# A change to a kernel

A Trainium2 kernel in raw Bass. Each change is traced through the code before it is run; then its result is given, and at the end why.

## The inputs

From the reference program:

~~~python
D_MODEL = 1024
BATCH = 1
SEQ = 256
DEPTH = 1
MEM_LEN = 256
HEAD_DIM = 64
LRU_WIDTH = D_MODEL // 2
LRU_BLOCKS = 8
LRU_BLOCK_W = LRU_WIDTH // LRU_BLOCKS
CONV_W = 4
LRU_C = 8.0
MOBA_HEADS = 4
MOBA_WIDTH = MOBA_HEADS * HEAD_DIM
MOBA_BLOCK = 256
MOBA_TOPK = 3
Q_CHUNK = 128
MEM_HEADS = 4
MEM_WIDTH = MEM_HEADS * HEAD_DIM
MIX_WIDTH = LRU_WIDTH + MOBA_WIDTH + MEM_WIDTH
IN_WIDTH = 2 * LRU_WIDTH + 3 * MOBA_WIDTH + MEM_WIDTH
D_FF = ((8 * D_MODEL // 3 + 127) // 128) * 128
NORM_EPS = 1e-6
DEPTH_2 = 2
CONV_DIM = 512
CONV_WIDTH = 3
NSA_HEADS = 8
NSA_GROUPS = 2
HEADS_PER_GROUP = NSA_HEADS // NSA_GROUPS
ROT_DIM = HEAD_DIM // 4
ROPE_THETA = 500000.0
CMP_BLOCK = 32
CMP_STRIDE = 16
CMP_HIDDEN = 256
SLC_BLOCK = 64
N_SELECT = 16
WINDOW = 512
MEM_HEAD_DIM = 128
D_FF_2 = 2816
Q_BLOCK = 128
EPS = 1e-6
NEG = -1e30
BIG = 1e30
MIX_IN = 3 * CONV_DIM + NSA_HEADS * HEAD_DIM + 6 * NSA_GROUPS * HEAD_DIM + 3 * NSA_HEADS + MEM_HEADS * MEM_HEAD_DIM + 3 * D_MODEL
def setup_inputs(seed=0):
    out = dict(first_inputs(seed))
    for name, value in second_inputs(seed + 1).items():
        if name != "x":
            out[name + "_2"] = value
    return out
def setup_inputs(seed=0):
    import zlib
    import numpy as np
    out = dict(_drawn_inputs(seed))
    spreads = {}
    factors = {'ffn1_norm': 3.093,
     'mix_norm': 3.153,
     'mem_norm': 8.0,
     'lru_a_b': 55.08,
     'lru_x_b': 46.236,
     'moba_q_norm': 8.0,
     'moba_k_norm': 8.0,
     'mem_q_norm': 8.0,
     'mem_k_norm': 8.0,
     'ffn2_norm': 10.843,
     'mem_norm_2': 39.869,
     'cmp_pos_k_2': 64.0,
     'cmp_k_b1_2': 200.0,
     'cmp_v_b1_2': 200.0,
     'lru_conv_b': 4.967,
     'ffn1_norm_pre_2': 38.467,
     'ffn1_norm_post_2': 55.275,
     'mix_norm_post_2': 30.786,
     'cmp_pos_v_2': 8.0,
     'cmp_k_w1_2': 8.0,
     'cmp_k_w2_2': 8.0,
     'cmp_v_w1_2': 8.0,
     'cmp_v_w2_2': 8.0,
     'w_branch_nsa_2': 6.361,
     'ffn2_norm_pre_2': 44.349,
     'ffn2_norm_post_2': 64.0,
     'conv_w_2': 4.635,
     'w_branch_conv_2': 4.719}
    for name, (base, spread) in spreads.items():
        noise = np.random.default_rng([zlib.crc32(name.encode()), seed]).standard_normal(out[name].shape)
        drawn = base * np.exp(spread * noise) if base else spread * noise
        out[name] = __import__('jax').numpy.asarray(drawn.astype(out[name].dtype))
    for name, factor in factors.items():
        out[name] = (out[name] * factor).astype(out[name].dtype)
    return out
~~~

## The kernel

This version passes the check below. Parts that the changes do not touch are left out, as marked.

~~~python
from contextlib import ExitStack
import numpy as np
import concourse.bass as bass
from concourse import mybir
F32 = mybir.dt.float32
F32R = mybir.dt.float32r
I32 = mybir.dt.int32
ALU = mybir.AluOpType
ACT = mybir.ActivationFunctionType
AX_X = mybir.AxisListType.X
P = 128
T = 256
TT = T // P
D = 1024
# ... lines 15 to 22 left out
HD = 64
# ... lines 24 to 38 left out
RING = 3
CHUNK = 256
CHUNKS = D_FF // CHUNK
FFN_UNITS = 3 * CHUNKS
# ... lines 43 to 45 left out
B1_FFN2 = B1_OUT + 4
B1_UNITS = B1_FFN2 + FFN_UNITS
L_FFN1 = 0
# ... lines 49 to 54 left out
L_OUT = L_BR + 6
L_FFN2 = L_OUT + 4
L_UNITS = L_FFN2 + FFN_UNITS
UNITS = B1_UNITS + LAYERS * L_UNITS
F1_MEM, F1_LRU_X, F1_QK, F1_GATE, F1_VC, F1_MEMQ, F1_FILLS = 0, 2, 4, 6, 10, 12, 15
# ... lines 60 to 62 left out
F_CMP, F_HID, F_ROT, F_KCVC, F_FILLS = (22, 27), (26, 31), (23, 25, 28, 30), 33, 42
# ... lines 64 to 84 left out
    at = 0
# ... lines 86 to 98 left out
    def __init__(self, layer=None):
        self.layer = layer
    def at(self, first, per_layer, k):
        return k if self.layer is None else self.layer * per_layer + (first + k)
# ... lines 103 to 115 left out
class Steps:
    def __init__(self, eng, sem, first, per_layer):
        self.eng, self.sem, self.totals = eng, sem, (first, per_layer)
    def enter(self, sec):
        self.sec, self.n = sec, 0
# ... lines 121 to 124 left out
    def after(self, value):
        self.eng.wait_ge(self.sem, value)
    def link(self, ins):
        self.after(self.mark(ins))
    def leave(self):
        want = self.totals[0 if self.sec.layer is None else 1]
        assert self.n == want, (self.n, self.totals)
class Job:
    def __init__(self, q, k, v, bias, scale, keys, causal, m, row, tile, first, last, factor=None):
        self.q, self.k, self.v, self.bias, self.scale = q, k, v, bias, scale
        self.keys, self.causal, self.m, self.row = keys, causal, m, row
        self.tile, self.first, self.last, self.factor = tile, first, last, factor
# ... lines 137 to 149 left out
def build(nc, stream, b1_params, l_params, post_in, x_in, mem1_in, mem2_in, pos_in, const_in, alibi_in, out):
    with ExitStack() as ctx:
# ... lines 152 to 164 left out
        x = new("x", [P, TT, D])
        r_scaled = room(8192)
        xs = place("xs", [P, TT, D], r_scaled)
# ... lines 168 to 173 left out
        post = new("post", [P, D])
# ... lines 175 to 179 left out
        mem_in = place("mem_in", [P, TT, D], r_big)
# ... lines 181 to 229 left out
        hT_last = [place(f"hT_last_{part}", [P, 2, T], r_pT + 2048 * n, F32R) for n, part in enumerate(("hi", "lo"))]
# ... lines 231 to 245 left out
        rstd = new("rstd", [P, 32])
# ... lines 247 to 263 left out
        ident = cst("ident")
# ... lines 265 to 270 left out
        def sem(name):
            return ctx.enter_context(nc.semaphore(name))
        landed = [sem(f"landed{s}") for s in range(RING)]
        hi_ready, lo_ready, unit_used = sem("hi_ready"), sem("lo_ready"), sem("unit_used")
        ident_loaded, x_loaded, mem_loaded = sem("ident_loaded"), [sem(f"x_loaded{i}") for i in range(TT)], sem("mem_loaded")
        tables_loaded, half_set = sem("tables_loaded"), sem("half_set")
        sq_ready, pow_asked, pow_ready = sem("sq_ready"), sem("pow_asked"), sem("pow_ready")
# ... lines 278 to 290 stand in the diff
        values_done, tile_hi, tile_lo = sem("values_done"), sem("tile_hi"), sem("tile_lo")
        trig_asked, trig_ready = sem("trig_asked"), sem("trig_ready")
        dve_step, pool_step = sem("dve_step"), sem("pool_step")
# ... lines 294 to 316 left out
        def jobs_of(sec):
            if sec.layer is None:
# ... lines 319 to 367 left out
        def tile_bank(sec, t):
            if sec.layer is None:
# ... lines 370 to 373 left out
        def tile_dst(sec, t):
            if sec.layer is None:
# ... lines 376 to 387 left out
            else:
                eng.wait_ge(sum1_ready, sec.at(2, 2, r // 2 + 1))
        def cols(c):
# ... lines 391 to 396 stand in the diff
            return (b1p if sec.layer is None else lp)("g_x")[:, KD * (k - k // 2):KD * (k - k // 2) + KD]
        def br_bank(w, k):
            if (w, k) == (1, 1):
# ... lines 400 to 402 left out
        def _(sp):
# ... lines 404 to 406 left out
            def load_turns(first, end):
                with sp.Fori(0, (end - first) // RING) as trip:
                    for n in range(first, first + RING):
                        load(n, trip)
            for i in range(TT):
                sp.dma_start(x[:, i, :], x_in[P * i:P * i + P, :]).then_inc(x_loaded[i], 16)
# ... lines 413 to 417 left out
            for layer in range(LAYERS):
                base = B1_UNITS + layer * L_UNITS
                turns = (base + 1 - at) // RING
                load_turns(at, at + RING * turns)
                at += RING * turns
                sp.dma_start(params[:, 0:LP_N], l_params[layer]).then_inc(params_loaded, 16)
            turns = (UNITS - at) // RING
            load_turns(at, at + RING * turns)
            for n in range(at + RING * turns, UNITS):
                load(n)
            for i in range(TT):
                for c in range(2):
                    sp.wait_ge(x_ready, 12 * (1 + LAYERS) - 3 + 2 * i + c)
                    sp.dma_start(out[P * i:P * i + P, cols(c)], x[:, i, cols(c)]).then_inc(stored, 16)
            sp.wait_ge(stored, 64)
        @block.gpsimd
        def _(pool):
# ... lines 435 to 437 left out
            def root(sec, k, place):
                pool.wait_ge(pow_asked, sec.at(*POWS, k + 1))
                nc.gpsimd.tensor_tensor(place(rstd), place(var), place(neg_half), ALU.pow).then_inc(pow_ready, 1)
# ... lines 441 to 454 left out
            step.link(nc.gpsimd.tensor_scalar(lam_t[:, 3, :], lam_t[:, 1, :], 2.0, None, ALU.add))
# ... lines 456 to 459 left out
            for odd in (15, 13, 11, 9, 7, 5, 3):
                step.link(nc.gpsimd.tensor_scalar(lam_t[:, 5, :], lam_t[:, 5, :], 1.0 / odd, None, ALU.add))
                step.link(nc.gpsimd.tensor_tensor(lam_t[:, 5, :], lam_t[:, 5, :], lam_t[:, 4, :], ALU.mult))
            step.link(nc.gpsimd.tensor_scalar(lam_t[:, 5, :], lam_t[:, 5, :], 1.0, 2.0, ALU.add, ALU.mult))
            step.link(nc.gpsimd.tensor_tensor(lam_t[:, 5, :], lam_t[:, 5, :], lam_t[:, 3, :], ALU.mult))
            step.link(nc.gpsimd.tensor_tensor(lam_t[:, 2, :], lam_t[:, 5, :], lam_t[:, 2, :], ALU.add))
# ... lines 466 to 475 left out
        def _(act):
# ... lines 477 to 481 left out
            def high_piece(sec, n, begin, end):
                s = sec.slot(n)
                if begin == 0:
                    act.wait_ge(unit_used, sec.unit(n - RING + 1))
                    act.wait_ge(landed[s], sec.landed(n))
                nc.scalar.activation(hi[:, s, begin:end], raw[:, s, begin:end], ACT.Copy).then_inc(hi_ready if end == UNIT else hi_piece, 1)
            def load_post(sec, r):
                act.dma_start(post, post_in[bass.ds(sec.layer * 3 + r, 1)].to_broadcast([P, D])).then_inc(post_loaded, 16)
            def x_squares(sec, r, i):
                for c in range(2):
                    if sec.layer is None and r == -1:
                        act.wait_ge(x_loaded[i], 16)
                    else:
                        act.wait_ge(x_ready, sec.at(12, 12, 4 * r + 2 * i + c + 1))
                    nc.scalar.activation(xs[:, i, cols(c)], x[:, i, cols(c)], ACT.Square,
                                         accum_out=sums[:, 2 * i + c:2 * i + c + 1]).then_inc(sq_ready, 1)
            def x_high(sec, k, turns=range(4)):
                gain = x_gain(sec, k)
                for r in turns:
                    act.wait_ge(xT_ready, sec.at(16, 16, 4 * k + r + 1))
                    for c in range(2):
# ... lines 503 to 508 stand in the diff
                nc.scalar.activation(norm_row, work[:, 2, 0:T], ACT.Copy, scale=ROOT_D).then_inc(row_ready, 1)
            def mem_high(sec, r, gain):
                act.wait_ge(xT_ready, sec.at(16, 16, 4 + r + 1))
# ... lines 512 to 515 left out
                ins.then_inc(xhi_ready, 1)
            def ffn(sec, u0, k, begin=None, mem_gain=None, more=True):
                c0 = sec.at(2 * CHUNKS, 2 * CHUNKS, k * CHUNKS)
                def silu(j):
                    act.wait_ge(scaled_ready, c0 + j + 1)
                    nc.scalar.activation(silu_a, silu_a, ACT.Silu).then_inc(silu_ready, 1)
                def high_h(j, n, trip=0):
                    act.wait_ge(h_ready, c0 + j + 1)
                    if n is not None:
                        act.wait_ge(unit_used, sec.unit(n + 1) + trip * RING)
                    nc.scalar.activation(hT_hi.rearrange("p f t -> p (f t)"), h_sb, ACT.Copy).then_inc(hThi_ready, 1)
                split_high(sec, u0 + 2)
                row_out(sec, k)
                split_high(sec, u0 + 3)
                silu(0)
                high_h(0, None)
                split_high(sec, u0 + 4)
                if begin:
                    begin()
                with act.Fori(1, CHUNKS - 1) as j:
                    split_high(sec, u0 + 2, j)
                    silu(j)
                    split_high(sec, u0 + 3, j)
                    high_h(j, u0 + 1, j)
                    split_high(sec, u0 + 4, j)
                last = CHUNKS - 1
                split_high(sec, u0 + 2 + 3 * last)
                silu(last)
                if mem_gain is not None:
                    mem_high(sec, 0, mem_gain)
                    mem_high(sec, 1, mem_gain)
                act.wait_ge(h_ready, c0 + last + 1)
                nc.scalar.activation(hT_last[0].rearrange("p f t -> p (f t)"), h_sb, ACT.Copy).then_inc(hThi_ready, 1)
                if more:
                    split_high(sec, u0 + FFN_UNITS)
# ... lines 551 to 558 stand in the diff
            def by_unit(sec, f, n, trip=0):
                act.wait_ge(unit_used, sec.unit(n + 1) + trip * RING)
                return work[:, f % 3, :]
# ... lines 562 to 584 left out
            act.dma_start(ident, const_in[:, 0:P]).then_inc(ident_loaded, 16)
# ... lines 586 to 599 left out
            def mem_squares(sec):
                act.wait_ge(mem_loaded, sec.at(16, 16, 16))
                for i in range(TT):
                    nc.scalar.activation(xs[:, i, :], mem_in[:, i, :], ACT.Square, accum_out=sums[:, i:i + 1]).then_inc(sq_ready, 1)
            ffn(sec, B1_FFN1, 0, lambda: mem_squares(sec), b1p("g_mem"))
# ... lines 605 to 672 left out
            act.wait_ge(evac_done, F1_FILLS)
# ... lines 674 to 678 left out
            split_high(sec, B1_FFN2)
            split_high(sec, B1_FFN2 + 1)
# ... lines 681 to 687 left out
            ffn(sec, B1_FFN2, 1, angles)
            split_high(sec, B1_UNITS + 1)
            for layer in range(LAYERS):
# ... lines 691 to 697 left out
                ffn(sec, L_FFN1, 0, lambda: mem_squares(sec), lp("g_mem"))
                for i in range(TT):
                    post_sums(sec, 0, L_MEM - 1, i)
# ... lines 701 to 718 left out
                for c in range(2):
                    for g in range(GROUPS):
                        part = bank[HD * g:HD * g + HD, T * c:T * c + T]
                        nc.scalar.activation(cmp_src[c][0:HD, g, :], part, ACT.Copy)
                        ins = nc.scalar.activation(cmp_src[c][HD:P, g, 0:T - 1], part[:, 1:T], ACT.Copy)
# ... lines 724 to 780 left out
                for p in range(len(jobs) // 2):
# ... lines 782 to 787 left out
                    for w, begin, end in merge_parts(p):
                        high_piece(sec, L_MERGE[w] + 2, P * begin, P * end)
                        if end == 2 * KD:
# ... lines 791 to 800 left out
                act.wait_ge(evac_done, sec.fill(F_FILLS))
# ... lines 802 to 810 left out
                    split_high(sec, L_BR + w + 2)
                for c in range(4):
                    act.wait_ge(merged_ready, layer * 4 + c + 1)
# ... lines 814 to 831 stand in the diff
            def split_low(sec, n, trip=0):
                s = sec.slot(n)
                dve.wait_ge(hi_ready, sec.unit(n + 1) + trip * RING)
                nc.vector.tensor_tensor(lo[:, s, :], raw[:, s, :], hi[:, s, :].bitcast(F32), ALU.subtract).then_inc(lo_ready, 1)
            def low_piece(sec, n, begin, end, count):
                s = sec.slot(n)
                if end == UNIT:
# ... lines 839 to 841 left out
                ins = nc.vector.tensor_tensor(lo[:, s, begin:end], raw[:, s, begin:end], hi[:, s, begin:end].bitcast(F32), ALU.subtract)
                if end == UNIT:
                    ins.then_inc(lo_ready, 1)
            def ask_root(c, parts, eps):
                nc.vector.tensor_scalar(var[:, c:c + 1], parts[:, 0:1], parts[:, 1:2], eps, ALU.add, ALU.add).then_inc(pow_asked, 1)
            def root_ready(sec, p):
                dve.wait_ge(pow_ready, sec.at(*POWS, p + 1))
            def x_scaled(sec, p, i):
                dve.wait_ge(x_ready, sec.at(12, 12, 2 * i + 2))
                dve.wait_ge(sq_ready, sec.at(14, 14, 6 + 2 * i + 2))
                ask_root(i, sums[:, 2 * i:2 * i + 2], D * EPS)
                root_ready(sec, p)
                nc.vector.tensor_scalar(xs[:, i, :], x[:, i, :], rstd[:, i:i + 1], ROOT_D, ALU.mult, ALU.mult).then_inc(xs_ready, 1)
            def norm_spread(sec, k, p):
                dve.wait_ge(sq_ready, sec.at(14, 14, (4, 14)[k]))
                parts = sums[:, 0:2 * TT].rearrange("p (i c) -> p i c", c=2)
                nc.vector.scalar_tensor_tensor(var[:, 0:TT], parts[:, :, 0], D * EPS, parts[:, :, 1], ALU.add, ALU.add).then_inc(pow_asked, 1)
                root_ready(sec, p)
                nc.vector.tensor_copy(spread, rstd[:, 0:TT].unsqueeze(2).to_broadcast([P, TT, P])).then_inc(spread_ready, 1)
                if sec.layer is None:
                    return step.mark(nc.vector.tensor_scalar(half_rstd, rstd[:, 0:TT], 0.5 * ROOT_D, None, ALU.mult))
                return step.mark(nc.vector.tensor_scalar(norm_eps, var[:, 0:TT], EPS, None, ALU.mult))
            def x_aside(sec, r):
                gain = x_gain(sec, 0)
                dve.wait_ge(xT_ready, r + 1)
                for kt in (2 * r, 2 * r + 1):
                    ins = nc.vector.tensor_scalar(xT_hi[:, kt, :], turned_bank(0, r)[:, T * (kt % 2):T * (kt % 2) + T], gain[:, kt:kt + 1],
                                                  None, ALU.mult)
                ins.then_inc(xhi_aside, 1)
            def x_low(sec, k, aside=()):
                gain = x_gain(sec, k)
                for r in range(4):
                    dve.wait_ge(xhi_ready, sec.at(16, 16, 4 * k + r + 1))
                    if r in aside:
                        dve.wait_ge(xhi_aside, aside.index(r) + 1)
                    for c in range(2):
                        kt = 2 * r + c
                        ins = nc.vector.scalar_tensor_tensor(xT_lo[:, kt, :], turned_bank(k, r)[:, T * c:T * c + T], gain[:, kt:kt + 1],
                                                             xT_hi[:, kt, :].bitcast(F32), ALU.mult, ALU.subtract)
                    ins.then_inc(xlo_ready, 1)
            def mem_scaled(sec, p):
                dve.wait_ge(sq_ready, sec.at(14, 14, 6))
                nc.vector.tensor_scalar(var[:, 4:4 + TT], sums[:, 0:TT], D * EPS, None, ALU.add).then_inc(pow_asked, 1)
                root_ready(sec, p)
                for i in range(TT):
                    nc.vector.tensor_scalar(xs[:, i, :], mem_in[:, i, :], rstd[:, 4 + i:5 + i], ROOT_D, ALU.mult,
                                            ALU.mult).then_inc(xs_ready, 1)
            def mem_low(sec, r, gain):
                dve.wait_ge(xhi_ready, sec.at(16, 16, 4 + r + 1))
# ... lines 891 to 895 left out
            def ffn(sec, u0, k, begin=None, mem_gain=None, more=True):
                c0 = sec.at(2 * CHUNKS, 2 * CHUNKS, k * CHUNKS)
                def scaled_a(j, n, trip=0):
                    dve.wait_ge(unit_used, sec.unit(n + 1) + trip * RING)
                    wait(dve, h_ready, c0 + j)
                    nc.vector.tensor_tensor(silu_a.rearrange("p (c t) -> p c t", c=2), work[:, 0, :].rearrange("p (c t) -> p c t", c=2),
                                            norm_row.unsqueeze(1).to_broadcast([P, 2, T]), ALU.mult).then_inc(scaled_ready, 1)
                def gated(j, n, trip=0):
                    dve.wait_ge(silu_ready, c0 + j + 1)
                    dve.wait_ge(unit_used, sec.unit(n + 1) + trip * RING)
                    wait(dve, hTlo_ready, c0 + j)
                    nc.vector.tensor_tensor(h_sb, silu_a, work[:, 1, :], ALU.mult).then_inc(h_ready, 1)
                def low_h(j, high, low):
                    dve.wait_ge(hThi_ready, c0 + j + 1)
                    nc.vector.tensor_tensor(low.rearrange("p f t -> p (f t)"), h_sb,
                                            high.rearrange("p f t -> p (f t)").bitcast(F32), ALU.subtract).then_inc(hTlo_ready, 1)
                split_low(sec, u0 + 2)
                dve.wait_ge(row_ready, sec.at(*ROWS, k + 1))
                scaled_a(0, u0)
                split_low(sec, u0 + 3)
                gated(0, u0 + 1)
                low_h(0, hT_hi, hT_lo)
                split_low(sec, u0 + 4)
                if begin:
                    begin()
                with dve.Fori(1, CHUNKS - 1) as j:
                    scaled_a(j, u0 - 1, j)
                    split_low(sec, u0 + 2, j)
                    gated(j, u0, j)
                    split_low(sec, u0 + 3, j)
                    low_h(j, hT_hi, hT_lo)
                    split_low(sec, u0 + 4, j)
                last = CHUNKS - 1
                scaled_a(last, u0 - 1 + 3 * last)
                split_low(sec, u0 + 2 + 3 * last)
                gated(last, u0 + 3 * last)
                if mem_gain is not None:
                    mem_low(sec, 0, mem_gain)
                    mem_low(sec, 1, mem_gain)
                low_h(last, *hT_last)
                if more:
                    split_low(sec, u0 + FFN_UNITS)
                if mem_gain is not None:
                    mem_low(sec, 2, mem_gain)
                    mem_low(sec, 3, mem_gain)
            def residual(sec, r, n, i, scale):
                for c in range(2):
                    sums_ready(dve, sec, r, n, i, c)
                    nc.vector.scalar_tensor_tensor(x[:, i, cols(c)], acc[:, 2 * i + c, :], scale or half_rstd[:, i:i + 1], x[:, i, cols(c)], ALU.mult,
                                                   ALU.add).then_inc(x_ready, 1)
            def post_residual(sec, r, p, scale, i, eps):
                scaled = []
                for c in range(2):
                    dve.wait_ge(ysq_ready, sec.at(0, 12, 4 * r + 2 * i + c + 1))
                    if c == 1:
                        ask_root(2 + i, ysums[:, 2 * i:2 * i + 2], eps)
                    elif i == 0:
                        dve.wait_ge(post_loaded, sec.at(0, 48, 16 * (r + 1)))
# ... lines 954 to 963 stand in the diff
                for i in range(TT):
                    w = job.width(i)
                    nc.vector.tensor_tensor_reduce(
                        out=prob[:, n % 2, i, 0:w], in0=score_bank(n)[:, T * i:T * i + w], in1=job.bias(i, w),
                        scale=-job.scale, scalar=BIG, op0=ALU.add, op1=ALU.min,
                        accum_out=soft[:, n % 2, 0, i:i + 1]).then_inc(scored, 1)
            def normalise(sec, n, job):
                dve.wait_ge(exp_ready, sec.at(2 * JOBS[0], 2 * JOBS[1], 2 * n + 2))
                step.link(nc.vector.reciprocal(soft[:, n % 2, 2, :], soft[:, n % 2, 1, :]))
                for i in range(TT):
                    p = prob[:, n % 2, i, 0:job.width(i)]
                    if job.factor is None:
# ... lines 976 to 993 left out
            step.after(norm_spread(sec, 0, 0))
            def begin():
# ... lines 996 to 1000 left out
            ffn(sec, B1_FFN1, 0, begin, b1p("g_mem"))
# ... lines 1002 to 1010 left out
            def head_roots(first, n, scratch=squares):
                for i in range(TT):
                    part, square = heads1[:, i, first:first + n, :], scratch[:, i, 0:n, :]
                    ins = nc.vector.tensor_tensor(square, part, part, ALU.mult)
# ... lines 1015 to 1018 left out
                nc.vector.tensor_scalar(head_sums(var, first, n), head_sums(sums, first, n), 1.0 / HD, EPS, ALU.mult,
                                        ALU.add).then_inc(pow_asked, 1)
            def head_scaled(p, first, n):
                root_ready(sec, p)
                for i in range(TT):
                    part = heads1[:, i, first:first + n, :]
                    ins = nc.vector.tensor_tensor(part, part, rstd[:, 16 * i + first:16 * i + first + n].unsqueeze(2).to_broadcast([P, n, HD]),
# ... lines 1026 to 1028 left out
            for half in range(2):
                split_low(sec, B1_LRU_X + half + 3)
                dve.wait_ge(evac_done, F1_LRU_X + half + 1)
                step.after(pads)
                for tap in range(CONV_W):
                    for c in (2 * half, 2 * half + 1):
                        shifted = lru_in[:, c, tap:tap + T]
                        if tap == 0:
                            m = step.mark(nc.vector.tensor_scalar(lru_xb[:, c, :], shifted, conv_w[:, c, 0:1],
                                                                  b1p("conv_b")[:, c:c + 1], ALU.mult, ALU.add))
                            continue
                        step.after(m - 1 + c % 2 if tap == 1 or c % 2 == 0 else m)
                        ins = nc.vector.scalar_tensor_tensor(lru_xb[:, c, :], shifted, conv_w[:, c, tap:tap + 1],
                                                             lru_xb[:, c, :], ALU.mult, ALU.add)
# ... lines 1043 to 1053 left out
            def lru_product(c):
# ... lines 1055 to 1058 left out
                ins = nc.vector.scalar_tensor_tensor(lru_m[:, c, :], lru_y[:, c, :], 1.0, lru_m[:, c, :], ALU.add, ALU.mult)
# ... lines 1060 to 1098 left out
            step.after(xi)
            step.link(nc.vector.tensor_tensor(lru_xb, lru_xb, lru_r, ALU.mult))
            for c in range(LRU_TILES):
                ins = nc.vector.tensor_tensor_scan(lru_m[:, c, :], lru_a[:, c, :], lru_xb[:, c, :], 0.0, ALU.mult, ALU.add)
# ... lines 1103 to 1110 left out
            split_low(sec, B1_FFN2)
            for i in range(TT):
                residual(sec, 1, B1_FFN2 - 1, i, 1.0)
            x_low(sec, 3)
            split_low(sec, B1_FFN2 + 1)
            step.after(norm_spread(sec, 1, 7))
            def angles():
# ... lines 1118 to 1130 left out
                nc.vector.tensor_scalar(angle[:, 4, :], angle[:, 3, :], -1.0, PI / 2, ALU.mult, ALU.add).then_inc(trig_asked, 1)
# ... lines 1132 to 1135 left out
            for layer in range(LAYERS):
# ... lines 1137 to 1160 left out
                def conv_tile(c):
                    for tap in range(CONV2_W):
# ... lines 1163 to 1165 left out
                        else:
                            step.link(nc.vector.scalar_tensor_tensor(conv_y[:, c, :], shifted, conv_w[:, c, tap:tap + 1],
                                                                     conv_y[:, c, :], ALU.mult, ALU.add))
# ... lines 1169 to 1176 left out
                for c, name in enumerate(("pos_k", "pos_v")):
                    for g in range(GROUPS):
                        base = cmp_src[c][:, g, :]
                        windows = bass.AP(base.tensor, base.offset, [base.ap[0], [2, CMP_PAIRS], [CMP_STRIDE, N_CMP]])
                        ins = nc.vector.tensor_tensor(cmp_x[c][:, :, g, :], windows,
                                                      lp(name).unsqueeze(2).to_broadcast([P, CMP_PAIRS, N_CMP]), ALU.add)
# ... lines 1183 to 1204 left out
                nc.vector.tensor_tensor(t2, rope_t[:, 2], rope_t[:, 3], ALU.add).then_inc(rot_ready, 1)
# ... lines 1206 to 1213 left out
                def merge_low(p):
                    for w, begin, end in merge_parts(p):
                        low_piece(sec, L_MERGE[w] + 2, P * begin, P * end, w - 4 + 1)
# ... lines 1217 to 1243 left out
                for w in range(6):
# ... lines 1245 to 1253 left out
                    for k in range(2):
# ... lines 1255 to 1261 left out
                        if b == 0:
                            nc.vector.tensor_tensor(merged[:, c, :], bank, g, ALU.mult).then_inc(br_read, 1)
                            continue
# ... lines 1265 to 1267 left out
                        if b == 2:
                            step.after(partial[2 * half + k])
                        ins = nc.vector.tensor_tensor(merged[:, c, :], merged[:, c, :], t, ALU.add)
# ... lines 1271 to 1278 left out
                for i in range(TT):
                    post_residual(sec, 1, 6 + i, 1.0, i, D * EPS)
                x_low(sec, 3)
                split_low(sec, L_FFN2 + 1)
                step.after(norm_spread(sec, 1, 8))
                ffn(sec, L_FFN2, 1, more=layer + 1 < LAYERS)
# ... lines 1285 to 1288 left out
        def _(pe):
# ... lines 1290 to 1295 left out
            def rows_half(sec, n, half, i, dst, a_hi, a_lo, first=0, ready=None):
                s = sec.slot(n)
                for q in range(4):
                    kt = 4 * half + q
                    if ready:
                        ready(kt)
# ... lines 1302 to 1317 left out
            def channel_steps(sec, bank, n, a, begin=0, end=2 * KD):
                s = sec.slot(n)
                for at in range(begin, end):
                    c, kt = divmod(at, KD)
                    w = slice(P * at, P * at + P)
# ... lines 1323 to 1329 stand in the diff
                    for c in range(2):
                        for kt in kts:
                            at = P * (KD * c + kt)
                            last = nc.tensor.matmul(work[:, part, T * c:T * c + T], w[:, s, at:at + P], a[:, kt, :],
                                                    start=(turn, c, kt) == (0, 0, 0), stop=(turn, c, kt) == (2, 1, KD - 1))
                    return last
                def norm_turned():
                    pe.wait_ge(spread_ready, sec.at(*ROWS, k + 1))
                    for i in range(TT):
                        last = nc.tensor.transpose(work[:, 2, P * i:P * i + P], spread[:, i, :], ident)
                    last.then_inc(spread_turned, 1)
                for parts in ((0, 1),) if together else ((0,), (1,)):
# ... lines 1342 to 1347 stand in the diff
                                    pe.wait_ge(xhi_aside, r // 2 + 1)
                            for part in parts:
                                part_products(part, turn, (2 * r, 2 * r + 1))
                for part in range(2):
                    if part == 1:
                        norm_turned()
                    parts_ready(sec, n + part)
                    part_products(part, 2, range(KD)).then_inc(unit_used, 1)
            def channels(sec, n, f, trip=0, a=(xT_hi, xT_lo), begin=0, end=2 * KD):
                if begin == 0:
                    bank_free(sec, f, trip)
                    parts_ready(sec, n, trip)
                last = channel_steps(sec, work[:, f % 3, :], n, a, begin, end)
                if end == 2 * KD:
                    last.then_inc(unit_used, 1)
            def transposes(sec, f, src):
                bank_free(sec, f)
                for c in range(2):
                    for i in range(TT):
                        last = nc.tensor.transpose(work[:, f % 3, T * c + P * i:T * c + P * i + P], src(c, i), ident)
                last.then_inc(small_ready, 1)
# ... lines 1369 to 1396 stand in the diff
                if r >= 2:
                    pe.wait_ge(xlo_ready, sec.at(16, 16, 4 + r - 1))
                for c in range(2):
                    for i in range(TT):
                        at = T * c + P * i
                        last = nc.tensor.transpose(work[:, 2 + r % 2, at:at + P], xs[:, i, P * (2 * r + c):P * (2 * r + c) + P], ident)
# ... lines 1403 to 1409 stand in the diff
                        pe.wait_ge((scaled_ready, h_ready)[part], c0 + j)
                        parts_ready(sec, n + part, trip)
                        channel_steps(sec, work[:, part, :], n + part, (xT_hi, xT_lo)).then_inc(unit_used, 1)
                def out_tile(n, i, h, first=False, final=False):
                    s = sec.slot(n)
                    for c in range(2):
                        for f in range(2):
                            w = slice(D * f + 512 * c, D * f + 512 * c + 512)
                            last = product(acc[:, 2 * i + c, :], h[0][:, f, P * i:P * i + P], h[1][:, f, P * i:P * i + P],
                                           hi[:, s, w], lo[:, s, w], first and f == 0, final and f == 1)
                        if final and (i, c) == (1, 0):
                            last.then_inc(sum1_ready, 1)
                    return last
                def chunk_out(n, j, trip, first=False):
                    pe.wait_ge(hTlo_ready, c0 + j + 1)
                    parts_ready(sec, n, trip)
# ... lines 1426 to 1432 stand in the diff
                    chunk_in(u0 - 1, j, j)
                    chunk_out(u0 + 1, j - 1, j)
                j = CHUNKS - 1
                chunk_in(u0 + 3 * j - 1, j, 0)
                if mem:
                    mem_transposed(sec, 0)
                    mem_transposed(sec, 1)
                before, last_unit = u0 + 3 * j + 1, u0 + FFN_UNITS - 1
                pe.wait_ge(hTlo_ready, c0 + j)
                parts_ready(sec, before)
                out_tile(before, 0, (hT_hi, hT_lo))
                if mem:
                    mem_transposed(sec, 2)
                    mem_transposed(sec, 3)
                pe.wait_ge(hTlo_ready, c0 + j + 1)
                parts_ready(sec, last_unit)
                out_tile(last_unit, 0, hT_last, final=True).then_inc(sum0_ready, 1)
                out_tile(before, 1, (hT_hi, hT_lo)).then_inc(unit_used, 1)
                out_tile(last_unit, 1, hT_last, final=True).then_inc(unit_used, 1)
            def output(sec, n, a, ready, first=0):
                for c in range(2):
                    parts_ready(sec, n + c)
                    for i in range(TT):
                        last = rows_half(sec, n + c, first, i, acc[:, 2 * i + c, :], *a, first, ready if (c, i) == (0, 0) else None)
                    last.then_inc(unit_used, 1)
                parts_ready(sec, n + 2)
                for i in range(TT):
                    for c in range(2):
                        if i == 0 and c == 1:
                            parts_ready(sec, n + 3)
                        last = rows_half(sec, n + 2 + c, 1 - first, i, acc[:, 2 * i + c, :], *a, first, ready if (c, i) == (0, 0) else None)
# ... lines 1464 to 1478 left out
            def turn(sec, p, jobs):
                for n in pair_of(p):
                    job = jobs[n]
                    pe.wait_ge(p_ready, sec.at(2 * JOBS[0], 2 * JOBS[1], 2 * n + 2))
                    for kt, i, at in job.blocks():
                        r = job.rows(kt)
                        last = nc.tensor.transpose(score_bank(n)[0:r, at:at + P], prob[:, n % 2, i, P * kt:P * kt + r], ident)
# ... lines 1486 to 1492 left out
            def values(sec, p, jobs):
                a, b = pair_of(p)
                pe.wait_ge(pT_copied, sec.at(*JOBS, b + 1))
                banks = 2 if sec.layer is None else 1
# ... lines 1497 to 1501 left out
                    last = value(jobs[n], n, kt)
                last.then_inc(values_done, 1)
# ... lines 1504 to 1510 stand in the diff
            rows_unit(sec, B1_MEM, F1_MEM, 0, (memT_hi, memT_lo))
            xs_transposed(sec)
# ... lines 1513 to 1526 left out
            def head_turn(name):
                kind = HEADS[name]
                for c in range(2):
                    for i in range(TT):
                        pieces = heads1[:, i, 4 * kind + 2 * c:4 * kind + 2 * c + 2, :].rearrange("p h d -> p (h d)")
                        last = nc.tensor.transpose(head_bank(name)[:, T * c + P * i:T * c + P * i + P], pieces, ident)
# ... lines 1533 to 1545 left out
            for p in range(len(jobs) // 2):
                g, q = divmod(p, 2)
                channels(sec, B1_LRU_G + g, F1_LRU_G[g], begin=8 * q, end=8 * q + 8)
# ... lines 1549 to 1552 left out
                turn(sec, p, jobs)
# ... lines 1554 to 1560 left out
            def mixed_ready(kt):
                if kt == LRU_TILES:
                    pe.wait_ge(tile_lo, jobs[-1].tile)
                elif kt == KD - 1:
                    pe.wait_ge(tile_lo, jobs[-1].tile + 1)
# ... lines 1566 to 1577 stand in the diff
                xs_transposed(sec)
                rows(sec, L_MEM + 2, F_MEMV, (memT_hi, memT_lo))
                with pe.Fori(0, 2) as trip:
# ... lines 1581 to 1594 left out
                for i in range(TT):
                    last = nc.tensor.transpose(work[:, F_GATE_T % 3, GATES * i:GATES * i + GATES], gate_rows[:, P * i:P * i + P],
                                               ident[0:GATES, 0:GATES])
# ... lines 1598 to 1615 left out
                def hidden(c):
                    n = GROUPS * N_CMP
                    for t in range(2):
                        last = nc.tensor.transpose(work[:, F_HID[c] % 3, n * t:n * t + n], cmp_rows[c][:, P * t:P * t + P], ident[0:n, 0:n])
# ... lines 1620 to 1653 left out
                for p in range(len(jobs) // 2):
                    for kind, k in STEP_WORK.get(p, ()):
                        step_work(kind, k)
                    for w, begin, end in merge_parts(p):
                        channels(sec, L_MERGE[w], F_MERGE[w], begin=begin, end=end)
                    turn(sec, p, jobs)
# ... lines 1660 to 1679 left out
                pe.wait_ge(evac_done, sec.fill(F_FILLS))
# ... lines 1681 to 1686 left out
                branch(4)
                branch(5)
                def merged_pair(kt):
# ... lines 1690 to 1699 stand in the diff
TURN = float(2 * np.pi)
ROUND = 1.5 * 2.0 ** 23
def turn_parts():
    rest, parts = TURN, []
    for bits in (5, 14, 23):
        part = np.floor(rest * 2.0 ** bits) / 2.0 ** bits
        parts.append(float(part))
        rest -= part
    return parts + [float(np.float32(rest))]
# ... lines 1709 to 1719 left out
def ffn_units(w_in, w_out):
    into, outof = [], []
    for j in range(CHUNKS):
# ... lines 1723 to 1725 left out
        outof.append(w_out[CHUNK * j:CHUNK * (j + 1)].reshape(2, P, D).transpose(1, 0, 2).reshape(P, UNIT))
# ... lines 1727 to 1738 left out
        at, n = table[name]
# ... lines 1740 to 1746 left out
        at = 64 * (n % 2)
        t[at:at + 64, n // 2, at:at + 64] = w[n]
    return t
def constants():
# ... lines 1751 to 1753 left out
        at, n = CONST[name]
        made[:, at:at + n] = np.asarray(value, np.float32).reshape(P, n)
    distance = np.concatenate([q[:, None] - np.arange(P)[None], P + q[:, None] - np.arange(T)[None]], axis=1)
    put("ident", np.eye(P))
# ... lines 1758 to 1766 left out
def lay_out(a):
# ... lines 1768 to 1786 left out
    for l in range(LAYERS):
# ... lines 1788 to 1806 left out
        for name in ("conv", "mem", "nsa"):
# ... lines 1808 to 1812 left out
    return {"stream": np.stack(s), "b1_params": b1_params, "l_params": np.stack(l_params),
            "post": np.stack(post), "x": a["x"][0], "mem1": a["mem"][0], "mem2": a["mem_2"][0],
            "positions": np.ascontiguousarray(a["positions_2"][0].reshape(TT, P).T), "const": const, "alibi": alibi}
def kernel(**inputs):
# ... lines 1817 to 1820 left out
    ins = [nc.dram_tensor(name, a.shape, mybir.dt.from_np(a.dtype), kind="ExternalInput").ap() for name, a in arrays.items()]
    out = nc.dram_tensor("out", (T, D), F32, kind="ExternalOutput").ap()
    build(nc, *ins, out)
    result = run(nc, [arrays], core_ids=[0])
    return result.results[0]["out"].reshape(1, T, D)
~~~

## The check

Each version is built for the chip and then run in the instruction-level simulator with its race detector on. The run must end, and the outputs must be finite and agree with the reference within bounds. A version can fail by a data race, a semaphore race, a deadlock, NaN or inf, wrong values, a read of memory that it has not written, or a refusal by the build. The simulator fills memory that was never written with NaN and refuses most reads of bytes that still belong to an earlier tile. The race detector takes semaphore waits and drains, with what follows from them, as order. Queue order serves between TensorE's matmuls and transposes, except in the row-tile case below; on another engine it does not order a compute instruction's write after an earlier compute instruction's read, whatever the distance. It also counts as data races, when nothing orders them, two engines on one PSUM bank and 32-partition quadrant, reads included; two matmuls from different row tiles of one tiling mode into one bank and quadrant; and two Pool instructions in which different Q7 cores both read or both write the same 16 partitions, the cores being counted from each operand's start partition. A wait on an engine's compute instruction covers its earlier compute instructions. Most reads of SBUF or PSUM bytes last written under another tensor's name are refused, padding included.

## Change 1, to the kernel above

~~~diff
--- before.py
+++ after.py
@@ -278,13 +278,13 @@
         xs_ready, xT_ready = sem("xs_ready"), sem("xT_ready")
         xhi_ready, xlo_ready = sem("xhi_ready"), sem("xlo_ready")
         gains_loaded, params_loaded, post_loaded = sem("gains_loaded"), sem("params_loaded"), sem("post_loaded")
-        xhi_aside = sem("xhi_aside")
+        xhi_aside, xhi_first = sem("xhi_aside"), sem("xhi_first")
         spread_ready, spread_turned, row_ready = sem("spread_ready"), sem("spread_turned"), sem("row_ready")
         scaled_ready = sem("scaled_ready")
         silu_ready, h_ready = sem("silu_ready"), sem("h_ready")
         hThi_ready, hTlo_ready = sem("hThi_ready"), sem("hTlo_ready")
         sum0_ready, sum1_ready = sem("sum0_ready"), sem("sum1_ready")
-        ysq_ready, x_ready = sem("ysq_ready"), sem("x_ready")
+        ysq_ready, x_ready, x_first = sem("ysq_ready"), sem("x_ready"), sem("x_first")
         small_ready, evac_done = sem("small_ready"), sem("evac_done")
         qk_ready, scored, exp_ready, p_ready = sem("qk_ready"), sem("scored"), sem("exp_ready"), sem("p_ready")
         pT_ready, pT_copied = sem("pT_ready"), sem("pT_copied")
@@ -391,6 +391,8 @@
             return slice(512 * c, 512 * c + 512)
         def x_norm_at(k):
             return {0: 0, 2: 4, 3: 6}[k]
+        def entry(sec, k):
+            return 1 if sec.layer is None else 2 + 2 * sec.layer + k // 3
         def turned_bank(k, r):
             return acc[:, r, :] if k == 2 else (work[:, 2, :], work[:, 3, :], acc[:, 0, :], acc[:, 1, :])[r]
         def x_gain(sec, k):
@@ -503,6 +505,8 @@
                         kt = 2 * r + c
                         ins = nc.scalar.activation(xT_hi[:, kt, :], turned_bank(k, r)[:, T * c:T * c + T], ACT.Copy,
                                                    scale=gain[:, kt:kt + 1])
+                        if kt == 0 and k != 2 and len(turns) == 4:
+                            ins.then_inc(xhi_first, 1)
                     ins.then_inc(xhi_ready, 4 // len(turns))
             def row_out(sec, k):
                 act.wait_ge(spread_turned, sec.at(*ROWS, k + 1))
@@ -551,8 +555,8 @@
                 if mem_gain is not None:
                     mem_high(sec, 2, mem_gain)
                     mem_high(sec, 3, mem_gain)
-            def post_sums(sec, r, n, i):
-                for c in range(2):
+            def post_sums(sec, r, n, i, cs=range(2)):
+                for c in cs:
                     sums_ready(act, sec, r, n, i, c)
                     nc.scalar.activation(xs[:, i, cols(c)], acc[:, 2 * i + c, :], ACT.Square,
                                          accum_out=ysums[:, 2 * i + c:2 * i + c + 1]).then_inc(ysq_ready, 1)
@@ -814,18 +818,19 @@
                     nc.scalar.activation(pair(merged_hi, c), pair(merged, c), ACT.Copy).then_inc(mhi_ready, 1)
                 for w in range(3):
                     split_high(sec, L_OUT + w + 2)
-                for i in range(TT):
-                    post_sums(sec, 1, L_FFN2 - 1, i)
+                post_sums(sec, 1, L_FFN2 - 1, 0)
+                post_sums(sec, 1, L_FFN2 - 1, 1, (0,))
                 split_high(sec, L_FFN2 + 1)
+                post_sums(sec, 1, L_FFN2 - 1, 1, (1,))
                 x_high(sec, 3)
                 load_post(sec, 2)
                 for i in range(TT):
                     x_squares(sec, 1, i)
                 ffn(sec, L_FFN2, 1, more=layer + 1 < LAYERS)
-                for i in range(TT):
-                    post_sums(sec, 2, L_UNITS - 1, i)
+                post_sums(sec, 2, L_UNITS - 1, 0)
                 if layer + 1 < LAYERS:
                     split_high(sec, L_UNITS + 1)
+                post_sums(sec, 2, L_UNITS - 1, 1)
         @block.vector
         def _(dve):
             step = Steps(dve, dve_step, DVE_STEPS[0], DVE_STEPS[1])
@@ -954,10 +959,10 @@
                     scaled.append(step.mark(nc.vector.scalar_tensor_tensor(xs[:, i, cols(c)], acc[:, 2 * i + c, :], scale * ROOT_D,
                                                                            post[:, cols(c)], ALU.mult, ALU.mult)))
                 root_ready(sec, p)
-                for c in range(2):
-                    step.after(scaled[c])
-                    nc.vector.scalar_tensor_tensor(x[:, i, cols(c)], xs[:, i, cols(c)], rstd[:, 2 + i:3 + i], x[:, i, cols(c)],
-                                                   ALU.mult, ALU.add).then_inc(x_ready, 1)
+                for begin, end in ((0, 256), (256, 512), (512, D)) if r > 0 and i == 1 else ((0, 512), (512, D)):
+                    step.after(scaled[begin // 512])
+                    nc.vector.scalar_tensor_tensor(x[:, i, begin:end], xs[:, i, begin:end], rstd[:, 2 + i:3 + i], x[:, i, begin:end],
+                                                   ALU.mult, ALU.add).then_inc(x_ready if end % 512 == 0 else x_first, 1)
             def score(sec, n, job):
                 dve.wait_ge(qk_ready, sec.at(*JOBS, n + 1))
                 nc.vector.memset(soft[:, n % 2, 2, :], 0.0)
@@ -1323,7 +1328,7 @@
                     last = product(bank[:, T * c:T * c + T], hi[:, s, w], lo[:, s, w], a[0][:, kt, :], a[1][:, kt, :],
                                    kt == 0, kt == KD - 1)
                 return last
-            def first_chunk(sec, n, k, together):
+            def first_chunk(sec, n, k, together, rest):
                 def part_products(part, turn, kts):
                     s = sec.slot(n + part)
                     w, a = ((hi, xT_hi), (hi, xT_lo), (lo, xT_hi))[turn]
@@ -1342,6 +1347,15 @@
                     pe.wait_ge(hi_ready, sec.unit(n + parts[-1] + 1))
                     for turn in range(2):
                         for r in range(4):
+                            if rest and (turn, r) == (0, 0):
+                                pe.wait_ge(xhi_first, entry(sec, k))
+                                for part in parts:
+                                    part_products(part, turn, (0,))
+                                rest()
+                                pe.wait_ge(xhi_ready, sec.at(16, 16, 12 * k + 1))
+                                for part in parts:
+                                    part_products(part, turn, (1,))
+                                continue
                             if parts[0] == 0:
                                 pe.wait_ge((xhi_ready, xlo_ready)[turn], sec.at(16, 16, 12 * k + r + 1))
                                 if not together and turn == 0 and r % 2:
@@ -1369,28 +1383,44 @@
             def keep_clock(n):
                 for _ in range(n):
                     nc.tensor.matmul(work[:, 0, 0:P], ident, ident, start=True, stop=True)
-            def x_turned(sec, k, src, ready):
-                for i, rs in ((0, range(4)), (1, range(2)), (1, range(2, 4))):
-                    ready(i, rs[-1] // 2)
-                    for r in rs:
-                        for c in range(2):
-                            kt = 2 * r + c
-                            last = nc.tensor.transpose(turned_bank(k, r)[:, T * c + P * i:T * c + P * i + P], src[:, i, P * kt:P * kt + P], ident)
-                        if i == 1:
-                            last.then_inc(xT_ready, 1)
+            def turned(k, src, i, r):
+                for c in range(2):
+                    kt = 2 * r + c
+                    last = nc.tensor.transpose(turned_bank(k, r)[:, T * c + P * i:T * c + P * i + P], src[:, i, P * kt:P * kt + P], ident)
+                if i == 1:
+                    last.then_inc(xT_ready, 1)
+            def x_loaded_turned():
+                for i in range(TT):
+                    pe.wait_ge(x_loaded[i], 16)
+                    for r in range(4):
+                        turned(0, x, i, r)
             def x_transposed(sec, k, before):
-                def loaded(i, c):
-                    if (i, c) != (1, 1):
-                        pe.wait_ge(x_loaded[i], 16)
                 def updated(i, c):
-                    if i == 1 and c == 0:
-                        keep_clock(WAITING[sec.layer, k])
                     pe.wait_ge(x_ready, sec.at(12, 12, 4 * {0: -1, 3: 1}[k] + 2 * i + c + 1))
+                def rest():
+                    updated(1, 1)
+                    for r in (2, 3):
+                        turned(k, x, 1, r)
                 wait(pe, evac_done, sec.fill(before))
-                x_turned(sec, k, x, loaded if (sec.layer, k) == (None, 0) else updated)
+                if (sec.layer, k) in ((None, 3), (0, 0)):
+                    updated(1, 0)
+                    for i, r in ((0, 0), (1, 0), (0, 1), (1, 1), (0, 2), (0, 3)):
+                        turned(k, x, i, r)
+                    return rest
+                updated(0, 1)
+                for r in range(4):
+                    turned(k, x, 0, r)
+                keep_clock(FILLERS)
+                pe.wait_ge(x_first, 2 if k == 0 else 2 * sec.layer + 1)
+                turned(k, x, 1, 0)
+                updated(1, 0)
+                turned(k, x, 1, 1)
+                return rest
             def xs_transposed(sec):
                 pe.wait_ge(xs_ready, sec.at(4, 4, 4))
-                x_turned(sec, 2, xs, lambda i, c: None)
+                for i in range(TT):
+                    for r in range(4):
+                        turned(2, xs, i, r)
             def mem_transposed(sec, r):
                 if r == 0:
                     pe.wait_ge(xs_ready, sec.at(4, 4, 2))
@@ -1403,7 +1433,7 @@
                 last.then_inc(xT_ready, 1)
             def operand_ready(sec, k):
                 pe.wait_ge(xlo_ready, sec.at(16, 16, 4 * k + 4))
-            def ffn(sec, u0, k, mem=False, together=True):
+            def ffn(sec, u0, k, mem=False, together=True, rest=None):
                 c0 = sec.at(2 * CHUNKS, 2 * CHUNKS, k * CHUNKS)
                 def chunk_in(n, j, trip):
                     for part in range(2):
@@ -1426,7 +1456,7 @@
                     for i in range(TT):
                         last = out_tile(n, i, (hT_hi, hT_lo), first)
                     last.then_inc(unit_used, 1)
-                first_chunk(sec, u0, k, together)
+                first_chunk(sec, u0, k, together, rest)
                 chunk_in(u0 + 2, 1, 0)
                 chunk_out(u0 + 4, 0, 0, first=True)
                 with pe.Fori(2, CHUNKS - 1) as j:
@@ -1504,7 +1534,7 @@
             sec = Section()
             pe.wait_ge(ident_loaded, 16)
             keep_clock(4)
-            x_transposed(sec, 0, 0)
+            x_loaded_turned()
             keep_clock(6)
             ffn(sec, B1_FFN1, 0, mem=True, together=False)
             operand_ready(sec, 1)
@@ -1566,12 +1596,12 @@
                 elif kt == 0:
                     pe.wait_ge(lrulo_ready, 1)
             output(sec, B1_OUT, (mix_hi, mix_lo), mixed_ready, first=1)
-            x_transposed(sec, 3, F1_FILLS)
-            ffn(sec, B1_FFN2, 1)
+            rest = x_transposed(sec, 3, F1_FILLS)
+            ffn(sec, B1_FFN2, 1, rest=rest)
             for layer in range(LAYERS):
                 sec = Section(layer)
-                x_transposed(sec, 0, 0)
-                ffn(sec, L_FFN1, 0, mem=True)
+                rest = x_transposed(sec, 0, 0)
+                ffn(sec, L_FFN1, 0, mem=True, rest=rest)
                 operand_ready(sec, 1)
                 for w in range(2):
                     channels(sec, L_MEM + w, F_MEMK + w, a=(memT_hi, memT_lo))
@@ -1690,10 +1720,10 @@
                     if kt % 2 == 0:
                         pe.wait_ge(mlo_ready, layer * 4 + (kt // 2 + 1))
                 output(sec, L_OUT, (merged_hi, merged_lo), merged_pair)
-                x_transposed(sec, 3, F_FILLS)
-                ffn(sec, L_FFN2, 1)
+                rest = x_transposed(sec, 3, F_FILLS)
+                ffn(sec, L_FFN2, 1, rest=rest)
 X_AT = 217 * 512 + 320
-WAITING = {(None, 3): 0, (0, 0): 0, (0, 3): 10, (1, 0): 10, (1, 3): 10}
+FILLERS = 4
 POOL_STEPS = 23
 DVE_STEPS = (53, 62)
 PI = float(np.float32(np.nextafter(np.float32(np.pi), np.float32(0))))
~~~

### Trace

1. The hunks in order.
   - New semaphores `xhi_first` and `x_first`; new helper `entry(sec, k)`.
   - ACT `x_high`: an increment of `xhi_first` on kt 0.
   - ACT `post_sums` gains `cs`, and calls are reordered around `split_high(L_FFN2 + 1)` and `split_high(L_UNITS + 1)`.
   - DVE `post_residual`: for r > 0 and i == 1, three writes of x, the first raising `x_first`.
   - PE `first_chunk`: takes `rest`, splits turn 0, r 0.
   - PE `x_transposed` is rewritten, `x_loaded_turned` and `turned` are new; `WAITING` becomes `FILLERS`.

2. Count of `xhi_first`. It rises when `kt == 0 and k != 2 and len(turns) == 4`. B1 k=0 has `x_aside`, with `xhi_ready` raised by `4 // len(turns)`, so that call uses two turns and raises nothing. B1 k=3 gives 1, layer 0 k=0 gives 2, k=3 gives 3, layer 1 k=0 gives 4, k=3 gives 5. `entry`: B1 returns 1; layer 0 gives 2+0+0=2 and 2+0+1=3; layer 1 gives 4 and 5. The counts match, provided the unseen layer k=0 call has the default turns, as the printed k=3 call does.

3. Count of `x_first`. `post_residual` with r > 0 and i == 1 raises it once per r. The printed call is r=1; r=2 follows in lines 1285-1287, and r=0 raises none. Layer 0: r=1 gives 1, r=2 gives 2. Layer 1: r=1 gives 3, r=2 gives 4. PE waits `2 if k == 0 else 2 * sec.layer + 1`. The early-return branch covers (None,3) and (0,0), so k=0 is reached only for layer 1, needing layer 0's r=2, value 2. k=3 needs 1 and 3. All match. `x_ready` still receives two per call, because ends 512 and 1024 are multiples of 512 and end 256 goes to `x_first`.

4. DVE pieces. `scaled[begin // 512]`: 0, 0, 1, correct. The two halves write disjoint columns of x, each reading the same slice of xs and itself. A wait at `x_ready` covers the earlier `x_first` instruction on DVE. `step.after` adds no mark, so `DVE_STEPS` is unaffected. After the last layer `x_first` is left at 4 with no waiter; harmless.

5. Does `turned` read only written x? The bank of r uses columns 256r to 256r+255. `turned(1, 0)` after `x_first` reads x[1, 0:256]: written. `updated(1,0)` then r=1 reads 256:512. `rest` waits `updated(1,1)` and reads r=2,3. For i=0, `updated(0,1)` covers all of row 0. For the (None,3) and (0,0) branch: `updated(1,0)` waits base+3, covering row 0 both halves and row 1 columns 0:512; it turns (0,0),(1,0),(0,1),(1,1),(0,2),(0,3). Correct.

6. `xT_ready` order: raised only when i == 1, r 0, 1 before `rest`, 2, 3 inside it. ACT waits `4k + r + 1` in order, and the banks are work 2, work 3, acc 0, acc 1. r=0's completion has both i halves written earlier on PE, in program order, so the count is sound.

7. Bank conflicts. Turned r=2,3 go to `acc[:,0]`, `acc[:,1]`. Row-0 transposes into acc 0 start after `updated(0,1)` in the later path. Do ACT and DVE still read acc 0 and acc 1? For i=0 `post_sums` and the scale read acc[:, 0] and acc[:, 1]; `scaled` marks and ysq precede x_ready of (0,1) through `step.after` and the `ysq_ready` waits. So acc 0,1 are finished with. The residual in (None,3) reads acc[:, 2i+c], with i=0 reading acc 0,1, ended by the x_ready it raises. Row 1 uses acc 2,3, not touched by turns. The old code also turned row 0 after `updated(0,1)`. For banks work 2 and 3, `wait`'s treatment of the fill count for k=0 with `before` 0 is not printed, yet its line is unchanged.

8. `keep_clock(4)` writes `work[:,0]` on PE after `updated(0,1)`. Is work 0 still read by ACT or DVE? For k=3 `evac_done` at `F_FILLS` covers the fills, and the `x_ready` that `updated(0,1)` waits for comes from DVE after its branch reads of work 0. For layer 1 k=0, the readers of work 0 are `scaled_a` of the last chunk, whose h chain ends before sum0_ready. Old WAITING used work 0 at (0,3),(1,0),(1,3), the same three places as now. In order, the later first_chunk writes work 0 with start. Closed.

9. `first_chunk` products. Here parts=(0,1) since `together` is True wherever `rest` is given; B1_FFN1 with `together=False` passes none. At turn 0, r 0: wait `xhi_first`, `part_products(part, 0, (0,))`. The condition `start=(turn, c, kt) == (0,0,0)` marks c 0 kt 0 in bank `work[:, part]`. Then kt 0, c 1 in columns T.. without start: bits clear, overwrite. Next `rest()` and kt 1. kt=0 is still first issued per bank, and c=1 kt=0 follows it. Each part is its own bank. The order within each sum does not change. Between them are transposes into acc 0 and acc 1, other banks, whose clearing touches nothing of work 0/1. Could transposes of i=1 into acc 0 disturb i=0's earlier data? Bits only are cleared; transposes overwrite, never accumulate here.

10. Does the kt 0 product need `hi`? `pe.wait_ge(hi_ready, ...)` stands above the loop for `parts[-1]`, unit n+1. In the transposing flow `hi_ready` of unit n+1 = L_FFN2+1 is raised by `split_high(L_FFN2 + 1)`, which now runs before `post_sums(1, c=1)`. PE reaches `rest()` only after this wait and after `xhi_first`. ACT emits `xhi_first` in `x_high` after the last `post_sums`. Cycle test: x (1,1) needs `post_sums` (1,1), which needs `unit_used` of the last output unit; then ACT waits xT_ready r=0, which needs x_first. DVE computes x_first after `root_ready`, which needs the ask after c=1 ysq. ACT's ysq(1,1) precedes x_high. PE issues turn r 0 and r 1, then waits hi_ready and xhi_first; ACT r 0 needs only xT r 0. ACT then waits xT r=2 after r=1; PE gives it in `rest` before waiting xhi_ready r 0. No cycle.

11. Does the moved `split_high(L_FFN2+1)` wait on something PE frees later? Its wait is `unit_used ≥ n-RING+1`, for n=L_FFN2+1 meaning L_FFN2-2 used, which is L_OUT+2. In `output`, units n+2 and n+3 are used at the end, and the sum0 raise sits in left-out lines 1464-1467. PE finishes these without needing ACT's ysq. For `split_high(L_UNITS+1)` the unit L_UNITS-2 must be used: in `ffn` it is raised by `out_tile(before,1)` before the final. It does not need post_sums. The load into its slot is issued by SP. The lo of slot s: `split_low` stays in its old place on DVE. The hi slot overwritten by it belonged to a used unit, but DVE's lo subtraction of that unit preceded its use by PE. Closed. One SP hazard: the params DMA waits no ACT work in the printed lines.

12. SP's param load at the layer edge: `RING * turns` loads, with `turns = (base + 1 - at) // RING`, run before it; whether unit L_UNITS+1's load follows a wait-bearing param DMA matters. The DMA line carries no printed wait, though lines 404-406 and 413-417 are left out. `split_high(L_UNITS+1)` now lies before `post_sums(2, i=1)`. Unit base+1 loads after the params DMA at worst; SP issues that without waiting on x of this layer in the printed lines, so it lands. In the old code ACT did it just after, so a wait in SP ahead of that load on ysq or x_ready could close a cycle, and none is shown there.

13. xs reuse. `post_sums` writes squares into xs[:, i, cols(c)], DVE overwrites xs after `ysq_ready`, and `x_squares` writes xs after x_ready. With the split, x_squares (1,0) waits x_ready of end 512, which covers the 0:256 piece's xs read. PE never reads xs here. `x_high` writing xT_hi kt 0 earlier than before? It still waits xT_ready r 0, raised after the PE's earlier matmuls in order, so old xT_hi readers are done. xT_lo readers likewise.

14. x WAR: DVE's later writes of x follow PE transposes by far through sums. `x_first`'s write at row 1 overwrites x read by ACT `x_squares` and PE turns of the prior norm; those precede the sums read by `post_residual`. The `rest` transposes are issued before the ffn output on PE, covered by sum1_ready. Semaphore total grows by two; the Trainium skill gives 256 per core, and the names shown are far fewer.

15. The riskiest new access is the split start at kt 0 in `first_chunk` with `rest()` between; closed by one bank per part and `wait_ge(xhi_ready, ... 12 * k + 1)`. ACT reads work 2/3 while PE writes work 0/1 and acc 0/1: different banks. The waits line up in value and order, so the forecast is that the version finishes cleanly with unchanged values.

Verdict before the run: it passes the check (chance of passing: 80 in 100).

### Result

The version failed with a data race.

~~~text
RaceCondition: Single-core race (core 0)
WRITE(xT_hi_57) without proper synchronization with prior op READ(xT_hi_57) which is PE instruction #6596, but this WRITE is only synchronized with PE instructions through #6590.
Prior Instruction I-8601 :  PE Matmult out=[dt.float32@work_set+768:[[2048, 128], [1, 256]]] in=[dt.float32r@xT_hi_57_set:[[2048, 128], [1, 256]], dt.float32r@hi_50_set+3072:[[6144, 128], [1, 128]]] start_tensor_calc=False stop_tensor_calc=False tile_size=(128, 128) tile_position=(0, 0) 
Current Instruction I-1401 : ACT Activation wait:S[xT_ready]>=29 out=[dt.float32r@xT_hi_57_set:[[2048, 128], [1, 256]]] in=[dt.float32@work_set+1024:[[2048, 128], [1, 256]], 0, dt.float32@params_56_set+16:[[1092, 128], [1, 1]], 0] func=ActivationFunctionType.Copy  update:S[xhi_first]++1
~~~

## Trying a fix

The message sets an ACT write of `xT_hi` that waits for `xT_ready` 29 (layer 0, norm 3, r 0) against PE read #6596. That write is ordered only after PE #6590. Behind that last transpose of turn (1, 0) come two transposes of turn (1, 1) and four kt 0 products. The fourth is #6596: bank 1, column half 1, no start. So PE passed `wait_ge(xhi_first, entry(sec, k))` before this write raised `xhi_first`. In `first_chunk`, `k` is the index of the ffn, 0 or 1, as `12 * k` shows and `ffn(sec, L_FFN2, 1, rest=rest)` passes. The new `k // 3` turns 1 into 0, so PE waits for 2 where 3 is due, and for 4 instead of 5 in layer 1. A repair can supply those counts. `entry` has no other printed caller, so adding `k` there mends both layers.

~~~diff
--- before.py
+++ after.py
@@ -393,5 +393,5 @@
             return {0: 0, 2: 4, 3: 6}[k]
         def entry(sec, k):
-            return 1 if sec.layer is None else 2 + 2 * sec.layer + k // 3
+            return 1 if sec.layer is None else 2 + 2 * sec.layer + k
         def turned_bank(k, r):
             return acc[:, r, :] if k == 2 else (work[:, 2, :], work[:, 3, :], acc[:, 0, :], acc[:, 1, :])[r]
~~~

With ffn indices 0 and 1 the waits become 1, 2, 3, 4, 5, one for each `xhi_first` increment, so every kt 0 product follows its write. The longer wait closes no cycle: ACT needs only the r 0 transposes, which PE issues earlier. A count too high would hang, but only if a left-out layer call of `x_high` had other turns. A second fault behind the moved splits in layer 1 is the remaining risk. Chance of passing: 88 in 100.

The patched version passed the check.

The run confirms the cure: with the right count the race is gone, and the three-piece write, the early kt 0 products and the moved splits all stay. The added wait is exactly the order those products need. The pass also bears out the `xhi_first` counts that rest on left-out calls. The patched version was not run on a chip. No other printed place needs mending, and no run tested the other hunks alone.

## Why change 1 failed

The message asks for the write to be ordered after the read that came first in its run. What the kernel needs is the reverse, each product after the write that supplies its data, and neither order was there. Before the change, the `xhi_ready` wait at `12 * k + r + 1` stood ahead of every turn-0 product of this chunk, kt 0 included. A chip would be harmed: engines synchronise only through semaphores, as the Trainium skill states, so PE can multiply the previous norm's data.

The trace in hindsight. Step 2 went wrong: "layer 0 gives 2+0+0=2 and 2+0+1=3; layer 1 gives 4 and 5". It took k = 3 at the wait without following the argument from PE's `ffn` into `first_chunk(sec, u0, k, together, rest)`.

Step 9 then treated "wait `xhi_first`" as guarding the kt 0 product, and step 10 leaned on the same wait for its order. Step 13's "raised after the PE's earlier matmuls in order, so old xT_hi readers are done" holds for the readers of the earlier norm, but it does not reach the new kt 0 reads, which follow the r=0 increment of `xT_ready` on PE. Step 15 named the right place but closed it with the `xhi_ready` wait, which comes after the kt 0 products. Its "The waits line up in value and order" repeats the error of step 2.

To carry over. When a new semaphore's wait value is computed from an index, substitute the index the waiting function is actually called with; the same letter `k` may number norms on the producer's side and feed-forwards on the consumer's.
